# Transformer block: two FFNs around latent attention and gated convolution

A Trainium2 kernel in raw Bass for eight cores, and a series of changes to it. Each change is traced through the code, then its result is given.

Each of eight cores processes 4096 tokens in groups of 512, and `stage_order` interleaves the stages `f1`, `mx` and `f2` of neighbouring groups. The residual stream lives in two `xres` buffers, while weights stream piece by piece through the `ring` buffer, which `w_fill` fills ahead and `w_get` hands out. First loads come from `ws_d` on the `pool` queue with a cast to bf16; each piece is copied once to `scr_d`, and its later loads come from there on `sp`. The class `FW` records every instruction per engine and turns `Dep` objects, which hold the last writer and the readers, into semaphore waits. PSUM is used as eight banks handed out in rotation by `psum`.

## The inputs

The reference program's inputs, by name, type and shape, before any split over the cores:

~~~text
x: float32 [16, 2048, 1024]
positions: int32 [16, 2048]
ffn1_norm: float32 [1024]
ffn1_w_gate: float32 [1024, 2816]
ffn1_w_up: float32 [1024, 2816]
ffn1_w_down: float32 [2816, 1024]
mix_norm: float32 [1024]
w_in: float32 [1024, 5792]
gate_bias: float32 [2048]
q_a_norm: float32 [384]
w_uq: float32 [384, 768]
kv_a_norm: float32 [256]
w_uk: float32 [256, 512]
w_uv: float32 [256, 512]
q_head_norm: float32 [96]
k_head_norm: float32 [96]
w_proj_attn: float32 [512, 1024]
conv_w: float32 [3, 1024]
w_proj_conv: float32 [1024, 1024]
w_out: float32 [1024, 1024]
ffn2_norm: float32 [1024]
ffn2_w_gate: float32 [1024, 2816]
ffn2_w_up: float32 [1024, 2816]
ffn2_w_down: float32 [2816, 1024]
~~~

## The kernel

This version passes the check below. Parts that the changes do not touch are left out, as marked.

~~~python
import math
import numpy as np
import concourse.bass as bass
import concourse.mybir as mybir
from concourse.bass_utils import run_bass_kernel_spmd
F32 = mybir.dt.float32
BF16 = mybir.dt.bfloat16
I32 = mybir.dt.int32
AF = mybir.ActivationFunctionType
ALU = mybir.AluOpType
AX = mybir.AxisListType
NCORES = 8
S = 2048
D = 1024
DFF = 2816
NH = 8
DQK = 96
QL = 384
KVL = 256
TOK = 4096
G = 512
TPG = G // 128
NG = TOK // G
GPS = S // G
NTILE = TOK // 128
NFC = DFF // 128
EPS = 1e-6
NSLOT = 4
SLOTF = 5632
SM_SHIFT = math.sqrt(96.0)
KR = [(0, 4), (4, 11), (11, 22)]
NDELAY = 2
P_G1, P_GM, P_G2 = 0, 8, 16
P_GQ, P_GKV = 24, 27
P_GQH, P_GKH = 29, 125
P_GB = 221
P_CW = 237
P_INVF = 261
P_ID = 277
P_TRI = 405
P_GQC = 533
P_GKC = 534
NPAR = 535
class Dep:
    __slots__ = ("name", "w", "r", "excl")
    def __init__(self, name="", excl=False):
        self.name = name
        self.w = {}
        self.r = {}
        self.excl = excl
class Eng:
    def __init__(self, name):
        self.name = name
        self.sem = None
        self.count = 0
        self.ops = []
        self.known = {}
class FW:
    def __init__(self, nc):
        self.nc = nc
        self.sems = {}
        self.E = {k: Eng(k) for k in ("pe", "act", "dve", "pool", "sp")}
        for k, e in self.E.items():
            if k != "sp":
                e.sem = self.new_sem("e_" + k)
        self.dma_vals = {}
        self.nwaits = 0
        self.nops = 0
    def new_sem(self, name):
        self.sems[name] = self.nc.alloc_semaphore(name)
        return name
    def new_dma_sem(self, name):
        k = self.new_sem("d_" + name)
        self.dma_vals[k] = 0
        return k
    def _collect(self, eng, reads, writes):
        deps = {}
        def add(semk, val):
            if deps.get(semk, 0) < val:
                deps[semk] = val
# ... lines 81 to 99 left out
    def _emit_waits(self, eng, deps):
        for semk, val in deps.items():
            if eng.known.get(semk, 0) >= val:
                continue
            for e2 in self.E.values():
                if e2.sem == semk:
                    assert val <= e2.count, f"wait on unsignaled event {semk} {val}>{e2.count}"
            eng.known[semk] = val
            h = self.sems[semk]
            eng.ops.append(lambda e, h=h, val=val: e.wait_ge(h, val))
            self.nwaits += 1
    @staticmethod
    def _flat(lst):
        out = []
        for d in lst:
            if isinstance(d, (list, tuple)):
                out.extend(FW._flat(d))
            else:
                out.append(d)
        return out
    def op(self, engname, fn, reads=(), writes=(), signal=True):
        eng = self.E[engname]
        reads = self._flat(reads)
        writes = self._flat(writes)
        self._emit_waits(eng, self._collect(eng, reads, writes))
        self.nops += 1
        if signal:
            eng.count += 1
            val = eng.count
            h = self.sems[eng.sem]
            eng.ops.append(lambda e, fn=fn, h=h: fn(e).then_inc(h, 1))
        else:
            val = eng.count + 1
            eng.ops.append(lambda e, fn=fn: fn(e))
        ev = (val, eng.name)
        for d in writes:
            d.w = {eng.sem: ev}
            d.r = {}
        for d in reads:
            if any(d is w_ for w_ in writes):
                continue
            d.r[eng.sem] = ev
        return ev
    def dma(self, issuer, semk, fns, reads=(), writes=()):
        eng = self.E[issuer]
        reads = self._flat(reads)
        writes = self._flat(writes)
        self._emit_waits(eng, self._collect(eng, reads, writes))
        h = self.sems[semk]
        for fn in fns:
            self.dma_vals[semk] += 16
            eng.ops.append(lambda e, fn=fn, h=h: fn(e).then_inc(h, 16))
        ev = (self.dma_vals[semk], "dma:" + semk)
        for d in writes:
            d.w = {semk: ev}
            d.r = {}
        for d in reads:
            if any(d is w_ for w_ in writes):
                continue
            d.r[semk] = ev
        return ev
    def wait(self, engname, reads):
        eng = self.E[engname]
        self._emit_waits(eng, self._collect(eng, self._flat(reads), ()))
    def final_wait(self, engname, semks):
        eng = self.E[engname]
        for semk in semks:
            h = self.sems[semk]
            v = self.dma_vals[semk]
            if v > 0:
                eng.ops.append(lambda e, h=h, v=v: e.wait_ge(h, v))
    def replay(self):
        with self.nc.Block() as block:
            @block.tensor
            def _(e):
                for f in self.E["pe"].ops:
                    f(e)
            @block.scalar
            def _(e):
                for f in self.E["act"].ops:
                    f(e)
            @block.vector
            def _(e):
                for f in self.E["dve"].ops:
                    f(e)
            @block.gpsimd
            def _(e):
                for f in self.E["pool"].ops:
                    f(e)
            @block.sync
            def _(e):
                for f in self.E["sp"].ops:
                    f(e)
FFN_GU = 2 * 8 * 128
FFN_D = NFC * 128
RING = 14336
UQKV = 3 * 768 + 2 * 1024
NWS = 16
def piece_sizes():
# ... lines 199 to 212 left out
    return sz
def stage_order(ng):
    st = [("f1", 0)]
    if ng > 1:
        st.append(("f1", 1))
    for g in range(ng):
        st.append(("mx", g))
        if g >= 1 and g + 1 < ng:
            st.append(("f1", g + 1))
        st.append(("f2", g))
    return st
def pack_weights(inp):
    f32 = np.float32
    def kt(w):
        K, N = w.shape
        return w.reshape(K // 128, 128, N).transpose(1, 0, 2)
# ... lines 229 to 263 left out
def pack_params(inp):
    f32 = np.float32
    par = np.zeros((128, NPAR), f32)
    def col(v, n):
        return np.asarray(v, f32).reshape(n, 128).T
    par[:, P_G1:P_G1 + 8] = col(inp["ffn1_norm"], 8)
    par[:, P_GM:P_GM + 8] = col(inp["mix_norm"], 8)
    par[:, P_G2:P_G2 + 8] = col(inp["ffn2_norm"], 8)
# ... lines 272 to 288 left out
def build_program(ng=NG, order=None):
    recording = order is None
    order = [] if recording else order
    nc = bass.Bass("TRN2", target_bir_lowering=False)
    sizes = piece_sizes()
    offs = {}
    o = 0
    for n, F in sizes.items():
        offs[n] = o
        o += F
    WTOT = o
    x_d = nc.dram_tensor("x", [NG, 128, 8, G], F32, kind="ExternalInput").ap()
    pos_d = nc.dram_tensor("pos", [128, NTILE], I32, kind="ExternalInput").ap()
    par_d = nc.dram_tensor("par", [128, NPAR], F32, kind="ExternalInput").ap()
    ws_d = nc.dram_tensor("ws", [128, WTOT], F32, kind="ExternalInput").ap()
    scr_d = nc.dram_tensor("wscr", [128, WTOT], BF16, kind="Internal").ap()
    out_d = nc.dram_tensor("out", [NG, 128, 8, G], F32, kind="ExternalOutput").ap()
    fw = FW(nc)
    sb = nc.alloc_sbuf_tensor
    op = fw.op
    par = sb("par_sb", [128, NPAR], F32)
    d_parg = Dep("parg")
    d_par = [Dep("par"), d_parg]
    pos_t = sb("pos_sb", [128, NTILE], I32)
    d_pos = Dep("pos")
# ... lines 314 to 317 left out
    sinT = sb("sinT", [128, NTILE, 16], F32)
    cosT = sb("cosT", [128, NTILE, 16], F32)
    d_sin, d_cos = Dep("sin"), Dep("cos")
    negM = sb("negM", [128, 1], F32)
    d_negM = Dep("negM")
# ... lines 323 to 327 left out
    d_x = [[Dep(f"x{i}_{c}") for c in range(8)] for i in range(2)]
    hTb = [sb(f"hT{i}", [128, 8, G], BF16) for i in range(2)]
    d_hTb = [[Dep(f"hT{i}_{c}") for c in range(8)] for i in range(2)]
    actT = sb("actT", [128, NFC, G], BF16)
    d_act = [Dep(f"act{c}") for c in range(NFC)]
    KT = sb("KT", [128, NH, S], BF16)
    d_KT = [Dep(f"KT{t}") for t in range(S // 128)]
    Vc = sb("Vc", [128, S // 128, NH, 65], BF16)
    d_V = [Dep(f"V{t}") for t in range(S // 128)]
    QT = sb("QT", [128, NH, G], BF16)
# ... lines 338 to 341 left out
    d_attnT = [Dep(f"attnT{t}") for t in range(TPG)]
    convT = sb("convT", [128, 8, G], BF16)
    d_conv = [Dep(f"conv{c}") for c in range(8)]
    mrgT = QT
    d_mrg = [Dep(f"mrg{c}") for c in range(8)]
    carry = sb("carry", [128, 8, 2], F32)
    d_carry = [Dep(f"carry{c}") for c in range(8)]
    ring = sb("ring", [128, RING], BF16)
    s_w = [fw.new_dma_sem(f"w{i}") for i in range(NWS)]
    s_wh = [fw.new_dma_sem(f"wh{i}") for i in range(NWS)]
    uqkv = sb("uqkv", [128, UQKV], BF16)
    d_uqkv = Dep("uqkv")
    wqv = uqkv[:, 0:2304].rearrange("p (k n) -> p k n", k=3)
    wkv = uqkv[:, 2304:4352].rearrange("p (k n) -> p k n", k=2)
    sqb = [sb(f"sq{i}", [128, G], F32) for i in range(2)]
    d_sq = [Dep(f"sq{i}") for i in range(2)]
    onesB = sb("onesB", [128, 128], BF16)
    d_onesB = Dep("onesB")
    accs = [sb(f"acc{i}", [128, G], F32) for i in range(2)]
# ... lines 361 to 389 left out
    def act_view(c0, nch, dtype, n):
        ap = actT[:, c0:c0 + nch, :].rearrange("p a b -> p (a b)")
        if dtype == F32:
            ap = ap.bitcast(F32)
        return ap[:, 0:n], [d_act[c] for c in range(c0, c0 + nch)]
    conv_f = convT[:].rearrange("p a b -> p (a b)")
    SQ = conv_f[:, 0:3072].bitcast(F32).rearrange("p (h d) -> p h d", h=16)
# ... lines 397 to 417 left out
    d_xcs = [units[0][1], units[1][1]]
    zb = [units[2][0], units[3][0]]
    d_zb = [units[2][1], units[3][1]]
    ubv = [act_view(8 + 3 * i, 3, F32, 514) for i in range(2)]
    ub = [u[0] for u in ubv]
    d_ub = [u[1] for u in ubv]
    sa = [units[0][0], units[1][0]]
    d_sa = [units[0][1], units[1][1]]
# ... lines 426 to 441 left out
    banks = [nc.alloc_psum_tensor(f"bank{i}", [128, 512], F32) for i in range(8)]
    d_bank = [Dep(f"bank{i}", excl=True) for i in range(8)]
    ALLB = tuple(range(8))
    def psum(pool=ALLB):
        i = pools.get(pool, 0)
        pools[pool] = i + 1
        i = pool[i % len(pool)]
        return banks[i], d_bank[i]
    def bview(bank):
        return bank[:].bitcast(BF16).rearrange("p (a b) -> p a b", a=8)
    s_set = fw.new_dma_sem("set")
    s_uq = fw.new_dma_sem("uq")
    s_xin = [[fw.new_dma_sem(f"xin{i}_{c}") for c in range(8)] for i in range(2)]
    s_xout = [[fw.new_dma_sem(f"xout{i}_{c}") for c in range(8)] for i in range(2)]
    copy_at = {n: (0, 1, 1, 2)[i % 4] for i, n in enumerate(sizes)}
    seen = {}
    occ = []
    for n in order:
        occ.append(seen.get(n, 0))
        seen[n] = occ[-1] + 1
    s_cp = [fw.new_dma_sem(f"cp{i}") for i in range(8)]
    d_cp = [Dep(f"cp{i}") for i in range(8)]
    d_scr = {n: Dep("scr_" + n) for n in sizes}
    ncp = [0]
    ws = {"next": 0, "use": 0, "head": 0, "live": [], "old": [], "held": []}
    wdep = {}
    def w_fill(limit=None):
        while ws["next"] < (len(order) if limit is None else limit):
            i = ws["next"]
            F = sizes[order[i]]
            off = ws["head"]
            if off + F > RING:
                off = 0
            for (a, b, j) in ws["live"]:
                if a < off + F and off < b:
                    return
            if i >= NWS and any(j <= i - NWS for (_, _, j) in ws["live"]):
                return
            kill = [e for e in ws["old"] if e[0] < off + F and off < e[1]]
            old = []
            for (a, b, j) in ws["old"]:
                if a < off + F and off < b:
                    old += [(a_, b_, j) for (a_, b_) in ((a, off), (off + F, b)) if a_ < b_]
                else:
                    old.append((a, b, j))
            ws["old"] = old
            extra = [wdep[j] for (_, _, j) in kill]
            if i >= NWS:
                extra.append(wdep[i - NWS])
            d = Dep(f"wp{i}")
            wdep[i] = d
            wo_ = offs[order[i]]
            if occ[i] > copy_at[order[i]]:
                fw.dma("sp", s_wh[i % NWS],
                       [lambda e, off=off, wo_=wo_, F=F: e.dma_start(out=ring[:, off:off + F], in_=scr_d[:, wo_:wo_ + F])],
                       reads=[d_scr[order[i]]], writes=[d] + extra)
            else:
                fw.dma("pool", s_w[i % NWS],
                       [lambda e, off=off, wo_=wo_, F=F: e.dma_start(out=ring[:, off:off + F], in_=ws_d[:, wo_:wo_ + F])],
                       writes=[d] + extra)
            ws["live"].append((off, off + F, i))
            ws["next"] += 1
            ws["head"] = off + F
    def w_release(i):
        for e in ws["live"]:
            if e[2] == i:
                ws["live"].remove(e)
                ws["old"].append(e)
                return
    def w_get(name, keep=()):
        if recording:
            order.append(name)
            return ring[:, 0:sizes[name]], Dep("none")
        i = ws["use"]
        ws["use"] += 1
        assert order[i] == name, (order[i], name)
        for (hn, hi) in list(ws["held"]):
            if hn not in keep:
                w_release(hi)
                ws["held"].remove((hn, hi))
        w_fill()
        assert i in wdep, ("weight piece not issued", name)
        ws["held"].append((name, i))
        off = [e[0] for e in ws["live"] if e[2] == i][0]
        if occ[i] == copy_at[name] and seen[name] > occ[i] + 1:
            k = ncp[0] % 8
            ncp[0] += 1
            wo_, F = offs[name], sizes[name]
            fw.dma("sp", s_cp[k], [lambda e: e.dma_start(out=scr_d[:, wo_:wo_ + F], in_=ring[:, off:off + F])],
                   reads=[wdep[i]], writes=[d_scr[name], d_cp[k]])
        return ring[:, off:off + sizes[name]], wdep[i]
    def rsqrt_small(dst, d_dst, src, d_src, n, mul):
        ra = n_ra[:, 0:n]
        op("act", lambda e: e.activation(out=ra, in_=src, func=AF.Ln, scale=mul, bias=epsT[:]),
           reads=[d_src, d_epsT], writes=[d_nra])
        op("act", lambda e: e.activation(out=dst, in_=ra, func=AF.Exp, scale=-0.5), reads=[d_nra], writes=[d_dst])
    def norm_sq(xb, c, ai=0):
        dst, d_dst = (accs[ai], d_accs[ai]) if c == 0 else (sqb[c % 2], d_sq[c % 2])
        op("act", lambda e: e.activation(out=dst[:], in_=xres[xb][:, c, :], func=AF.Square),
           reads=[d_x[xb][c]], writes=[d_dst])
    def norm_add(c, ai=0):
        acc, d_acc = accs[ai], d_accs[ai]
        b = c % 2
        op("dve", lambda e: e.tensor_tensor(out=acc[:], in0=acc[:], in1=sqb[b][:], op=ALU.add),
           reads=[d_acc, d_sq[b]], writes=[d_acc])
    def norm_stat(xb, c, ai=0):
        norm_sq(xb, c, ai)
        if c > 0:
            norm_add(c, ai)
    def gain_only(xb, hb, gcol, c, eng, d_g):
        g_ = par[:, gcol + c:gcol + c + 1]
        if eng == "act":
            op("act", lambda e: e.activation(out=hTb[hb][:, c, :], in_=xres[xb][:, c, :], func=AF.Copy, scale=g_),
               reads=[d_x[xb][c], d_g], writes=[d_hTb[hb][c]])
        else:
            op("dve", lambda e: e.tensor_scalar(out=hTb[hb][:, c, :], in0=xres[xb][:, c, :], scalar1=g_, scalar2=None, op0=ALU.mult),
               reads=[d_x[xb][c], d_g], writes=[d_hTb[hb][c]])
    def ln_table():
        op("act", lambda e: e.activation(out=n_ra[:, 0:1], in_=epsT[:], func=AF.Ln), reads=[d_epsT], writes=[d_nra])
    def rms_of(pb, dpb):
        op("act", lambda e: e.activation(out=rbc[:], in_=pb[:], func=AF.Ln, bias=epsT[:]),
           reads=[dpb, d_epsT], writes=[d_rbc])
        op("act", lambda e: e.activation(out=rbc[:], in_=rbc[:], func=AF.Exp, scale=-0.5),
           reads=[d_rbc], writes=[d_rbc])
    def norm_direct(pb, dpb):
        op("pe", lambda e: e.matmul(pb[:], lhsT=onesD[:], rhs=accs[0][:], start=True, stop=False),
           reads=[d_ones, d_accs[0]], writes=[dpb], signal=False)
        op("pe", lambda e: e.matmul(pb[:], lhsT=onesD[:], rhs=sqb[1][:], start=False, stop=True),
           reads=[d_ones, d_sq[1]], writes=[dpb])
        rms_of(pb, dpb)
    def norm_finish(pool):
        pb, dpb = psum(pool)
        for i in range(3):
            op("pe", lambda e, i=i: e.matmul(pb[:], lhsT=onesB[:], rhs=acc3[i], start=(i == 0), stop=(i == 2)),
               reads=[d_onesB, d_acc3[i]], writes=[dpb], signal=(i == 2))
        rms_of(pb, dpb)
    def norm_split(ai=0, parts=None):
        acc, d_acc = accs[ai], d_accs[ai]
        p3, d3 = (acc3, d_acc3) if parts is None else parts
        op("dve", lambda e: e.tensor_copy(out=p3[0], in_=acc[:]), reads=[d_acc], writes=[d3[0]])
        op("dve", lambda e: e.tensor_tensor(out=acc[:], in0=acc[:], in1=p3[0], op=ALU.subtract),
           reads=[d_acc, d3[0]], writes=[d_acc])
        op("dve", lambda e: e.tensor_copy(out=p3[1], in_=acc[:]), reads=[d_acc], writes=[d3[1]])
        op("dve", lambda e: e.tensor_tensor(out=p3[2], in0=acc[:], in1=p3[1], op=ALU.subtract),
           reads=[d_acc, d3[1]], writes=[d3[2]])
# ... lines 587 to 591 left out
    d_KTn = d_KT[8:12]
    def norm_apply(xb, hb, gcol, c):
        dst, d_dst = (hN, [d_hN[c]] + (d_KTn if c == 0 else [])) if hb is None else (hTb[hb], [d_hTb[hb][c]])
        op("dve", lambda e: e.scalar_tensor_tensor(out=dst[:, c, :], in0=xres[xb][:, c, :],
                                                    scalar=par[:, gcol + c:gcol + c + 1], in1=rbc[:],
                                                    op0=ALU.mult, op1=ALU.mult),
           reads=[d_x[xb][c], d_rbc, d_par], writes=d_dst)
    FB, AB = (0, 1, 2, 3), (4, 5, 6, 7)
    def ffn(xb, hb, f, sched, stats_after=False, tail_store=None, cold=None):
        hT, d_hT = hTb[hb], d_hTb[hb]
        def gu_mm(parts, ks, h_, d_h, last=()):
            for k in ks:
                for (a_, wv, dw, pb, dpb) in parts:
                    op("pe", lambda e, k=k, a_=a_, wv=wv, pb=pb: e.matmul(pb[:], lhsT=wv[:, a_, k, :], rhs=h_[:, k, :],
                                                                          start=(k == 0), stop=(k == 7)),
                       reads=[dw, d_h[k], last if k == 7 else ()], writes=[dpb], signal=(k == 7))
        def gu_ev(c, bg, dbg, bu, dbu):
            b = c % 2
            op("act", lambda e: e.activation(out=sg[b][:], in_=bg[:], func=AF.Silu), reads=[dbg], writes=[d_sg[b]])
            op("dve", lambda e: e.tensor_tensor(out=actT[:, c, :], in0=sg[b][:], in1=bu[:], op=ALU.mult),
               reads=[d_sg[b], dbu], writes=[d_act[c]])
            for t in sched.get(c, ()):
                t()
        def scaled_ev(c, part, bg, dbg, bu, dbu):
            b = c % 2
            if part != 1:
                op("dve", lambda e: e.tensor_tensor(out=sg[b][:], in0=bg[:], in1=rbc[:], op=ALU.mult),
                   reads=[dbg, d_rbc], writes=[d_sg[b]])
                op("act", lambda e: e.activation(out=sg[b][:], in_=sg[b][:], func=AF.Silu), reads=[d_sg[b]], writes=[d_sg[b]])
                op("dve", lambda e: e.tensor_tensor(out=sqb[b][:], in0=bu[:], in1=rbc[:], op=ALU.mult),
                   reads=[dbu, d_rbc], writes=[d_sq[b]])
            if part != 0:
                op("dve", lambda e: e.tensor_tensor(out=actT[:, c, :], in0=sg[b][:], in1=sqb[b][:], op=ALU.mult),
                   reads=[d_sg[b], d_sq[b]], writes=[d_act[c]])
        def parts_of(c, bks=None, keep=()):
            wt, dw = w_get(f"{f}gu{c}", keep=keep)
            wv = wt.rearrange("p (a k m) -> p a k m", a=2, k=8)
            return [(a_, wv, dw) + (psum(FB) if bks is None else (banks[bks[a_]], d_bank[bks[a_]])) for a_ in range(2)]
# ... lines 630 to 684 left out
    def latents(hb, g):
# ... lines 686 to 688 left out
        ST = {}
# ... lines 690 to 708 left out
        def lat_stat():
            ps, dps = psum((6,))
            ST["ss"] = (ps, dps)
            for n in range(8):
                p3, d3 = (acc3, d_acc3) if n < 4 else (acc3k, d_acc3k)
                tt = n % 4
                for i in range(3):
                    op("pe", lambda e, n=n, i=i, p3=p3, tt=tt: e.matmul(ps[:, n:n + 1], lhsT=p3[i][:, tt * 128:(tt + 1) * 128],
                                                                        rhs=onecB[:], start=(n == 0 and i == 0), stop=(n == 7 and i == 2),
                                                                        skip_group_check=True),
                       reads=[d3[i], d_onecB], writes=[dps], signal=(n == 7 and i == 2))
        def kr_pe():
            wt, dw = w_get("kr")
            wv = wt.rearrange("p (k m) -> p k m", k=8)
            pl, dpl = psum((7,))
            for tt in range(TPG):
                for k in range(8):
                    op("pe", lambda e, k=k, tt=tt: e.matmul(pl[:, tt * 32:(tt + 1) * 32], lhsT=hT[:, k, tt * 128:(tt + 1) * 128],
                                                            rhs=wv[:, k, :], start=(k == 0), stop=(k == 7)),
                       reads=[dw, d_hT[k]], writes=[dpl], signal=(tt == TPG - 1 and k == 7))
            op("dve", lambda e: e.tensor_copy(out=krf[:], in_=pl[:, 0:128].rearrange("p (t d) -> p t d", t=TPG)),
               reads=[dpl], writes=[d_krf])
# ... lines 731 to 774 left out
        def t_stat(tt):
            op("dve", lambda e: e.tensor_reduce(out=ssh[:, 0:16], in_=SQ[:], axis=AX.X, op=ALU.add), reads=[d_SQ], writes=[d_ssh])
            rsqrt_small(rh[:, 0:16], d_rh, ssh[:, 0:16], d_ssh, 16, 1.0 / DQK)
# ... lines 778 to 809 left out
        def t_tr(tt):
# ... lines 811 to 821 left out
            op("dve", lambda e: e.tensor_scalar(out=QT[0:96, :, tsl], in0=tqv[0:96, :, :],
                                                 scalar1=par[0:96, P_GQC:P_GQC + 1], scalar2=None, op0=ALU.mult),
               reads=[d_tq, d_par], writes=[d_QT[tt]])
            op("act", lambda e: e.activation(out=KT[0:96, :, st * 128:(st + 1) * 128], in_=tkv[0:96, :, :], func=AF.Copy,
                                              scale=par[0:96, P_GKC:P_GKC + 1]),
               reads=[d_tk, d_par], writes=[d_KT[st]])
        return lat_pe, lat_stat, kr_pe, lat_fin, t_mm, t_stat, t_q, t_k, t_tr
    def latent_sched(xb, hb, g, norm):
        lat_pe, lat_stat, kr_pe, lat_fin, t_mm, t_stat, t_q, t_k, t_tr = latents(hb, g)
        L = lambda f, *a: (lambda: f(*a))
        sc = {4: [L(lat_pe, 0), L(lat_pe, 1)],
              5: [L(lat_pe, 2), L(lat_pe, 3)],
              6: [L(lat_pe, 4), L(kr_pe), L(norm_split, 0)],
              7: [L(norm_split, 1, (acc3k, d_acc3k))],
              8: [lat_stat, lat_fin]}
        if norm:
            sc[0] = [L(norm_split, 1)]
            sc[1] = [L(norm_finish, (4, 5))]
            sc[2] = [L(norm_apply, xb, hb, P_GM, c) for c in range(5)]
            sc[3] = [L(norm_apply, xb, hb, P_GM, c) for c in range(5, 8)]
        for tt in range(TPG):
            s0 = 9 + 5 * tt
            for i, f in ((0, t_mm), (1, t_stat), (2, t_q), (3, t_k)):
                sc.setdefault(s0 + i, []).append(L(f, tt))
            sc.setdefault(s0 + 5, []).append(L(t_tr, tt))
        return sc
    def rope(dst1, dst2, t1, t2, cosb, sinb, tmp, d_tmp, reads, writes, eng="dve"):
        a, b_, c_, d_ = tmp
        da, db, dc, dd = d_tmp
        op(eng, lambda e: e.tensor_tensor(out=a, in0=t1, in1=cosb, op=ALU.mult), reads=reads, writes=[da])
        op(eng, lambda e: e.tensor_tensor(out=b_, in0=t2, in1=sinb, op=ALU.mult), reads=reads, writes=[db])
        op(eng, lambda e: e.tensor_tensor(out=c_, in0=t1, in1=sinb, op=ALU.mult), reads=reads, writes=[dc])
        op(eng, lambda e: e.tensor_tensor(out=d_, in0=t2, in1=cosb, op=ALU.mult), reads=reads, writes=[dd])
        op(eng, lambda e: e.tensor_tensor(out=dst1, in0=a, in1=b_, op=ALU.subtract), reads=[da, db], writes=writes)
        op(eng, lambda e: e.tensor_tensor(out=dst2, in0=c_, in1=d_, op=ALU.add), reads=[dc, dd], writes=writes)
    SB_, OB_, CB_ = (0, 1, 2), (3, 4), (5, 6, 7)
    def mixer(xb, hb, g, side_m4, gload):
        gi = g % GPS
        hT, d_hT = hTb[hb], d_hTb[hb]
        dq = []
        def conv_stream():
            for u in range(24):
                c, i_ = u // 3, u % 3
                b = c % 2
                if i_ == 0:
                    wt, dw = w_get(f"conv{c}")
                    if gload is not None:
                        load_x(gload, c)
                    wv = wt.rearrange("p (k i m) -> p k i m", k=8, i=3)
                    cb = []
                if i_ == 1:
                    while dq:
                        dq.pop(0)()
                cb.append(psum(CB_))
                pb_, dpb_ = cb[i_]
                wi = (0, 2, 1)[i_]
                for k in range(8):
                    op("pe", lambda e, k=k, wv=wv, pb_=pb_, wi=wi: e.matmul(pb_[:], lhsT=wv[:, k, wi, :], rhs=hT[:, k, :],
                                                                           start=(k == 0), stop=(k == 7)),
                       reads=[dw, d_hT[k]], writes=[dpb_], signal=(k == 7))
                    if k == 7 and i_ == 0:
                        if gi <= 1:
                            op("act", lambda e, b=b, pb_=pb_: e.activation(out=xcs[b][:], in_=pb_[:], func=AF.Copy),
                               reads=[dpb_], writes=[d_xcs[b]])
                        else:
                            op("dve", lambda e, b=b, pb_=pb_: e.tensor_copy(out=xcs[b][:], in_=pb_[:]), reads=[dpb_], writes=[d_xcs[b]])
                    elif k == 7 and i_ == 1:
                        conv_gate(c, b, cb)
                    elif k == 7 and i_ == 2:
                        dq.append(lambda c=c, b=b, pb_=pb_, dpb_=dpb_: op("dve", lambda e: e.tensor_tensor(
                            out=convT[:, c, :], in0=pb_[:], in1=zb[b][:], op=ALU.mult), reads=[dpb_, d_zb[b]], writes=[d_conv[c]]))
                    yield
        def conv_gate(c, b, cb):
            pg, dpg = cb[1]
            cw0 = P_CW + c * 3
            if gi == 0:
                op("dve", lambda e: e.memset(ub[b][:, 0:2], 0.0), writes=[d_ub[b]])
            else:
                op("dve", lambda e: e.tensor_copy(out=ub[b][:, 0:2], in_=carry[:, c, :]), reads=[d_carry[c]], writes=[d_ub[b]])
            op("dve", lambda e: e.tensor_tensor(out=ub[b][:, 2:514], in0=pg[:], in1=xcs[b][:], op=ALU.mult),
               reads=[dpg, d_xcs[b]], writes=[d_ub[b]])
            dq.append(lambda: op("dve", lambda e: e.tensor_copy(out=carry[:, c, :], in_=ub[b][:, 512:514]),
                                 reads=[d_ub[b]], writes=[d_carry[c]]))
            if gi == 0:
                op("act", lambda e: e.activation(out=zb[b][:], in_=ub[b][:, 0:512], func=AF.Copy, scale=par[:, cw0:cw0 + 1]),
                   reads=[d_ub[b], d_par], writes=[d_zb[b]])
            else:
                dq.append(lambda: op("dve", lambda e: e.tensor_scalar(out=zb[b][:], in0=ub[b][:, 0:512],
                                                                       scalar1=par[:, cw0:cw0 + 1], scalar2=None, op0=ALU.mult),
                                     reads=[d_ub[b], d_par], writes=[d_zb[b]]))
            for k_ in (1, 2):
                dq.append(lambda k_=k_: op("dve", lambda e: e.scalar_tensor_tensor(
                    out=zb[b][:], in0=ub[b][:, k_:k_ + 512], scalar=par[:, cw0 + k_:cw0 + k_ + 1], in1=zb[b][:],
                    op0=ALU.mult, op1=ALU.add), reads=[d_ub[b], d_par, d_zb[b]], writes=[d_zb[b]]))
        qb = gi
        nkt = 4 * qb + 4
        sc = 1.0 / math.sqrt(DQK)
        steps = [(h, kt) for h in range(NH) for kt in range(nkt)]
        st_state = {}
        def emit_S(si):
# ... lines 922 to 925 left out
            ps, dps = psum(SB_)
            op("pe", lambda e: e.matmul(ps[:, 0:n], lhsT=KT[0:96, h, kt * 128:(kt + 1) * 128], rhs=QT[0:96, h, c0:512],
                                        start=True, stop=True),
               reads=[d_KT[kt]] + d_QT[jmin:], writes=[dps])
            pb = si % 4
            op("act", lambda e: e.activation(out=pt[pb][:, 0:n], in_=ps[:, 0:n], func=AF.Exp, scale=sc, bias=negM[:]),
               reads=[dps, d_negM], writes=[d_pt[pb]])
            if kt >= 4 * qb:
# ... lines 934 to 936 left out
        LOOK = 3
        nxt = 0
        i_ = pools.get(AB, 0)
        free = [AB[(i_ + n) % 4] for n in range(2)]
        pools[CB_] = [n for n in range(3) if CB_[n] in free][0]
        conv = conv_stream()
        cm = 0
        ns = len(steps)
        for si, (h, kt) in enumerate(steps):
            if si == 0:
                while cm < 5:
# ... lines 948 to 980 left out
        def attn_tr():
            for j in range(TPG):
                tb_, d_tb = psum(ALLB)
                tv = bview(tb_)
                for fc in range(4):
                    op("pe", lambda e, j=j, fc=fc, tv=tv: e.transpose(out=tv[:, fc, :], in_=attn_tok[:, j, fc * 128:(fc + 1) * 128],
                                                                     identity=identb[:]),
                       reads=[d_atok[j], d_id], writes=[d_tb], signal=(fc == 3))
                op("act", lambda e, j=j, tv=tv: e.activation(out=attnT[:, :, j * 128:(j + 1) * 128], in_=tv[:, 0:4, :], func=AF.Copy),
                   reads=[d_tb], writes=[d_attnT[j]])
        pools[ALLB] = 0
        for c in range(8):
# ... lines 993 to 1027 left out
            op("dve", lambda e, b=b, c=c: e.tensor_tensor(out=mrgT[:, c, :], in0=m1[b][:], in1=m2[b][:], op=ALU.add),
               reads=[d_m1[b], d_m2[b]], writes=[d_mrg[c]] + (d_QT if c == 0 else []))
            for t in side_m4.get(c, ()):
                t()
        def wo_mm(c, ks, wv, dw, po, dpo):
            for k in ks:
                op("pe", lambda e, k=k: e.matmul(po[:], lhsT=wv[:, k, :], rhs=mrgT[:, k, :], start=(k == 0), stop=(k == 7)),
                   reads=[dw, d_mrg[k]] + (d_QT if c == 7 and k == 7 else []), writes=[dpo], signal=(k == 7))
        def wo_ev(c, po, dpo):
            op("dve", lambda e: e.tensor_tensor(out=xres[xb][:, c, :], in0=po[:], in1=xres[xb][:, c, :], op=ALU.add),
               reads=[dpo, d_x[xb][c]], writes=[d_x[xb][c]])
            for t in side_m4.get(8 + c, ()):
                t()
        WB = (4, 5, 6, 7, 0, 1, 6, 0)
# ... lines 1042 to 1055 left out
            wo_ev(c, po, dpo)
        pools[FB] = 1
    def load_x(g, c):
        xb = g % 2
        fw.dma("sp", s_xin[xb][c], [lambda e: e.dma_start(out=xres[xb][:, c, :], in_=x_d[g, :, c, :])], writes=[d_x[xb][c]])
    def store_x(g, c):
        xb = g % 2
        fw.dma("sp", s_xout[xb][c], [lambda e: e.dma_start(out=out_d[g, :, c, :], in_=xres[xb][:, c, :])], reads=[d_x[xb][c]])
    s_parg = fw.new_dma_sem("parg")
    load_x(0, 0)
    fw.dma("sp", s_parg, [lambda e: e.dma_start(out=par[:, 0:P_GQH], in_=par_d[:, 0:P_GQH])], writes=[d_parg])
    for c in range(1, 8):
        load_x(0, c)
    fw.dma("sp", s_set, [lambda e: e.dma_start(out=par[:, P_GQH:NPAR], in_=par_d[:, P_GQH:NPAR]),
                         lambda e: e.dma_start(out=pos_t[:], in_=pos_d[:, :])], writes=[d_par[0], d_pos])
    op("dve", lambda e: e.memset(hTb[1][:, 0, :], 0.0), writes=[d_hTb[1][0]])
    op("dve", lambda e: e.memset(epsT[:], EPS), writes=[d_epsT])
    op("dve", lambda e: e.memset(onesD[:], 1.0 / D), writes=[d_ones])
    op("dve", lambda e: e.memset(onesB[:], 1.0 / D), writes=[d_onesB])
    op("dve", lambda e: e.memset(onecB[:], 1.0), writes=[d_onecB])
    op("dve", lambda e: e.memset(Vc[:, :, :, 64:65], 1.0), writes=d_V)
    for i in range(20):
        op("pe", lambda e: e.matmul(banks[7][:], lhsT=hTb[1][:, 0, 0:128], rhs=hTb[1][:, 0, :], start=True, stop=True),
           reads=[d_hTb[1][0]], writes=[d_bank[7]])
    if not recording:
        w_fill(1)
        fw.wait("pool", [d_x[0][2]])
        w_fill(2)
        fw.wait("pool", [d_x[0][6]])
        w_fill()
    ln_table()
    for c in range(8):
        gain_only(0, 0, P_G1, c, "dve" if c % 2 else "act", d_parg)
        norm_sq(0, c)
        if 1 < c:
            norm_add(c - 1)
    op("dve", lambda e: e.tensor_copy(out=identb[:], in_=par[:, P_ID:P_ID + 128]), reads=[d_par], writes=[d_id])
    op("dve", lambda e: e.tensor_copy(out=trib[:], in_=par[:, P_TRI:P_TRI + 128]), reads=[d_par], writes=[d_tri])
    op("dve", lambda e: e.memset(negM[:], -SM_SHIFT), writes=[d_negM])
    op("dve", lambda e: e.tensor_copy(out=posf[:], in_=pos_t[:]), reads=[d_pos], writes=[d_posf])
    TWO_PI = 2.0 * math.pi
    C1 = 6.28125
    C2 = TWO_PI - C1
    def angles():
        op("dve", lambda e: e.tensor_tensor(out=tA[:], in0=posf[:, :, None].broadcast_to([128, NTILE, 16]),
                                             in1=par[:, None, P_INVF:P_INVF + 16].broadcast_to([128, NTILE, 16]), op=ALU.mult),
           reads=[d_posf, d_par], writes=d_tA)
    def reduce_angle(shift):
        op("dve", lambda e: e.tensor_scalar(out=tB[:], in0=tA[:], scalar1=shift, scalar2=None, op0=ALU.add),
           reads=d_tA, writes=d_tB)
# ... lines 1106 to 1112 left out
        op("dve", lambda e: e.tensor_scalar(out=tB[:], in0=tB[:], scalar1=-3.1415925, scalar2=3.1415925, op0=ALU.max, op1=ALU.min),
           reads=d_tB, writes=d_tB)
    def sine(dst, d_dst):
        op("act", lambda e: e.activation(out=dst[:], in_=tB[:], func=AF.Sin), reads=d_tB, writes=[d_dst])
    def load_uqkv():
        fw.dma("pool", s_uq, [lambda e: e.dma_start(out=uqkv[:], in_=ws_d[:, offs["uqkv"]:offs["uqkv"] + UQKV])],
               writes=[d_uqkv])
    def merged(*ds):
        out = {}
        for d in ds:
            for k, v in d.items():
                out.setdefault(k, []).extend(v)
        return out
    L = lambda f, *a: (lambda: f(*a))
    stages = stage_order(ng)
    hb_of = {st: i % 2 for i, st in enumerate(stages)}
    if ng > 1:
        hb_of[("mx", 1)] = 2
    def plain_norm(xb, hb, gcol, stats, pool=AB):
        sc = {}
        n = 0
        if stats:
            for c in range(8):
                sc[c // 2] = sc.get(c // 2, []) + [L(norm_stat, xb, c)]
            n = 4
        sc[n] = sc.get(n, []) + [norm_split]
        sc[n + 1] = [L(norm_finish, pool)]
        for c in range(8):
            sc[n + 2 + c // 2] = sc.get(n + 2 + c // 2, []) + [L(norm_apply, xb, hb, gcol, c)]
        return sc
    for i, (kind, g) in enumerate(stages):
        xb = g % 2
        hb = hb_of[(kind, g)]
        nk, ng_ = stages[i + 1] if i + 1 < len(stages) else (None, None)
        if nk is not None:
            nhb = hb_of[(nk, ng_)]
        if kind == "mx":
            if nk == "f1":
                sm_ = plain_norm(ng_ % 2, nhb, P_G1, True, (0,))
            else:
                sm_ = {}
                for c in range(8):
                    sm_[8 + c] = [L(gain_only, xb, nhb, P_G2, c, "act", d_par), L(norm_sq, xb, c)]
                    if c > 1:
                        sm_[8 + c].append(L(norm_add, c - 1))
                sm_[15].append(ln_table)
                if g + 1 < ng:
                    sm_[0] = [L(norm_split, 1)]
                    sm_[1] = [L(norm_finish, (0,))]
                    for c in range(8):
                        sm_.setdefault(2 + c // 2, []).append(L(norm_apply, (g + 1) % 2, 2, P_GM, c))
            mixer(xb, hb, g, sm_, g + 1 if 1 <= g and g + 1 < ng else None)
            continue
        if nk == "mx" and kind == "f1" and ng_ == g:
            sched = {}
        elif nk == "mx":
            sched = latent_sched(ng_ % 2, nhb, ng_, stages[i - 1] != ("mx", g))
        elif nk == "f2":
            sched = plain_norm(ng_ % 2, nhb, P_G2, True)
        elif nk == "f1":
            sched = plain_norm(ng_ % 2, nhb, P_G1, True)
        else:
            sched = {}
        cold = (P_G1, 8) if i == 0 else (P_G2, 4) if kind == "f2" and stages[i - 1] == ("mx", g) else None
        if i == 0:
            if ng > 1:
                nsched = {16 + n: t for n, t in sched.items()}
                for c in range(8):
                    def lx(c=c):
                        fw.wait("sp", [d_act[4 + 3 * c // 2]])
                        load_x(1, c)
                    nsched[4 + 3 * c // 2] = nsched.get(4 + 3 * c // 2, []) + [lx]
                sched = nsched
            for n, t in ((8, angles), (9, L(reduce_angle, 0.0)), (11, L(sine, sinT, d_sin)),
                         (12, L(reduce_angle, 0.5 * math.pi)), (14, L(sine, cosT, d_cos)), (26, load_uqkv)):
                sched[n] = sched.get(n, []) + [t]
        if kind == "f1":
            ffn(xb, hb, "f1", sched, stats_after=True, cold=cold)
        else:
            def tail(c, g=g):
                store_x(g, c)
            ffn(xb, hb, "f2", sched, tail_store=tail, cold=cold)
    if recording:
        return order
    fw.final_wait("sp", [s for l in s_xout + [s_cp] for s in l])
    assert ws["use"] == len(order)
    fw.replay()
    return nc, WTOT, fw
_CACHE = {}
def kernel(**inputs):
    x = np.asarray(inputs["x"], np.float32)
    positions = np.asarray(inputs["positions"], np.int32)
    if "nc" not in _CACHE:
        _CACHE["nc"] = build_program(order=build_program())
    nc, WTOT, fw = _CACHE["nc"]
    ws = pack_weights(inputs)
    assert ws.shape == (128, WTOT), (ws.shape, WTOT)
    par = pack_params(inputs)
    in_maps = []
    for c in range(NCORES):
        xc = x[2 * c:2 * c + 2].reshape(NG, G, 8, 128).transpose(0, 3, 2, 1)
        pc = np.ascontiguousarray(positions[2 * c:2 * c + 2].reshape(NTILE, 128).T)
        in_maps.append({"x": np.ascontiguousarray(xc), "pos": pc, "par": par, "ws": ws})
    res = run_bass_kernel_spmd(nc, in_maps, core_ids=list(range(NCORES)))
    out = np.stack([np.asarray(r["out"], np.float32).transpose(0, 3, 2, 1).reshape(2, S, D) for r in res.results], axis=0)
    return out.reshape(16, S, D)
~~~

## The check

Each version is built for the chip and then run in the instruction-level simulator with its race detector on. The run must end, and the outputs must be finite and agree with the reference within bounds. A version can fail by a data race (a PSUM bank conflict among them), a semaphore race, a deadlock, NaN or inf, wrong values, a read of memory that it has not written, or a refusal by the build. The simulator fills memory that was never written with NaN and refuses most reads of bytes that still belong to an earlier tile.

## Change 1, to the kernel above

~~~diff
--- before.py
+++ after.py
@@ -478,13 +478,7 @@
             if i >= NWS and any(j <= i - NWS for (_, _, j) in ws["live"]):
                 return
             kill = [e for e in ws["old"] if e[0] < off + F and off < e[1]]
-            old = []
-            for (a, b, j) in ws["old"]:
-                if a < off + F and off < b:
-                    old += [(a_, b_, j) for (a_, b_) in ((a, off), (off + F, b)) if a_ < b_]
-                else:
-                    old.append((a, b, j))
-            ws["old"] = old
+            ws["old"] = [e for e in ws["old"] if not (e[0] < off + F and off < e[1])]
             extra = [wdep[j] for (_, _, j) in kill]
             if i >= NWS:
                 extra.append(wdep[i - NWS])
~~~

The change makes `w_fill` drop an entry of `ws["old"]` entirely once a new piece overlaps any part of it, where the kernel kept the parts not overlapped. Two things are to be checked: whether a later load into the rest of a dropped piece's `ring` bytes, from `sp` or `pool`, is still ordered after that piece's readers, and whether each `s_w` and `s_wh` semaphore is reused only after its earlier load.

A new load consults `ws["old"]`: `kill` lists the overlapped entries, and `extra = [wdep[j] for (_, _, j) in kill]` makes the load's queue wait for their PE readers. Pieces of 2048 (`FFN_GU`) and 2816 (`FFN_D`) overlap only in part in a `RING` of 14336. After 22 gate/up pieces and one wrap among the down pieces, the eighth down piece covers the first 768 elements of the fourth's bytes, and the next `f1gu0` takes the other 2048.

The down pieces are first occurrences on `pool`. The fourth's load erases the one gate/up entry still listed below it, and the eighth's erases the fourth's. The repeated `f1gu0` goes to `sp`, where `kill` is empty. Its `extra` is only `wdep[i - NWS]`, from other bytes, and `d_scr` names only a copy. A wait on `pool` does not itself hold back `sp`, and an `sp` copy waits for the load it copies and for an earlier copy, not for later waits on `pool`.

Semaphore reuse stays ordered by `extra.append(wdep[i - NWS])`. The `sp` load still writes `ring` unordered with the PE matmuls that read those bytes.

Verdict: it fails with a data race.

Result: the version failed with a data race.

~~~text
RaceCondition: Single-core race (core 0)
WRITE(ring) without proper synchronization with prior op READ(ring) which is PE instruction #343, but this WRITE is only synchronized with PE instructions through #342. The current op is SDMA packets on HWDGE queue of SP (qSPDynamicHW) engines 0,1,2,3,4,5,6,7,8,9,10,11,12,13,14,15 (#26 on engine 0).
Prior Instruction I-460 :  PE Matmult out=[dt.float32@bank1_set:[[512, 128], [1, 512]]] in=[dt.bfloat16@KT_set+1024:[[16384, 128], [1, 512]], dt.bfloat16@ring_set+12288:[[14336, 128], [1, 128]]] start_tensor_calc=True stop_tensor_calc=False tile_size=(128, 128) tile_position=(0, 0) 
[cut]
~~~

## Change 2, to the kernel above

~~~diff
--- before.py
+++ after.py
@@ -1191,10 +1191,13 @@
         else:
             def tail(c, g=g):
                 store_x(g, c)
+                if c == 7 and g + 2 < ng:
+                    for c_ in range(8):
+                        load_x(g + 2, c_)
             ffn(xb, hb, "f2", sched, tail_store=tail, cold=cold)
     if recording:
         return order
-    fw.final_wait("sp", [s for l in s_xout + [s_cp] for s in l])
+    fw.final_wait("sp", [s for l in s_xout for s in l])
     assert ws["use"] == len(order)
     fw.replay()
     return nc, WTOT, fw
~~~

The change has the `f2` tail also load group `g + 2` into `xres` after its last store, keeping the loads in `mixer`, and drops `s_cp` from `final_wait`. Two things are to be checked: whether both loads of each `xres` chunk are ordered after `store_x` and before any use of group `g + 2`, and whether every `s_cp` copy is waited for before the kernel ends.

`store_x(g, c)` lists `d_x[xb][c]` in `reads`, and `load_x(g + 2, c_)` lists the same `Dep` in `writes`, since `(g + 2) % 2` is `g % 2`. `sp` therefore waits for the chunk's `s_xout` count before it issues the load. `f2` of `g` is followed by `mx` of `g + 1`, whose `gload` is `g + 2`: groups 2 to 7 are loaded twice. The second load finds the first in `d.w` and waits for its `s_xin` count, so one load per semaphore is in flight. Both bring the same `x_d` slice, and in between the kernel works on the other `xres` buffer. `norm_stat` reads through `d_x`, so it waits for a landed load of group `g + 2`, whose bytes are the same either way.

A copy is issued only if `seen[name] > occ[i] + 1`, so a later occurrence of that piece exists. That occurrence has `occ[i] > copy_at[order[i]]` and loads on `sp` with `reads=[d_scr[order[i]]]`, whose writer is the `s_cp` event. Each copy is thus waited for on `sp` before `final_wait`.

Verdict: it passes the check.

Result: the version passed the check.

## Change 3, to the kernel above

~~~diff
--- before.py
+++ after.py
@@ -478,27 +478,16 @@
             if i >= NWS and any(j <= i - NWS for (_, _, j) in ws["live"]):
                 return
             kill = [e for e in ws["old"] if e[0] < off + F and off < e[1]]
-            old = []
-            for (a, b, j) in ws["old"]:
-                if a < off + F and off < b:
-                    old += [(a_, b_, j) for (a_, b_) in ((a, off), (off + F, b)) if a_ < b_]
-                else:
-                    old.append((a, b, j))
-            ws["old"] = old
+            ws["old"] = [e for e in ws["old"] if not (e[0] < off + F and off < e[1])]
             extra = [wdep[j] for (_, _, j) in kill]
             if i >= NWS:
                 extra.append(wdep[i - NWS])
             d = Dep(f"wp{i}")
             wdep[i] = d
             wo_ = offs[order[i]]
-            if occ[i] > copy_at[order[i]]:
-                fw.dma("sp", s_wh[i % NWS],
-                       [lambda e, off=off, wo_=wo_, F=F: e.dma_start(out=ring[:, off:off + F], in_=scr_d[:, wo_:wo_ + F])],
-                       reads=[d_scr[order[i]]], writes=[d] + extra)
-            else:
-                fw.dma("pool", s_w[i % NWS],
-                       [lambda e, off=off, wo_=wo_, F=F: e.dma_start(out=ring[:, off:off + F], in_=ws_d[:, wo_:wo_ + F])],
-                       writes=[d] + extra)
+            fw.dma("pool", s_w[i % NWS],
+                   [lambda e, off=off, wo_=wo_, F=F: e.dma_start(out=ring[:, off:off + F], in_=ws_d[:, wo_:wo_ + F])],
+                   writes=[d] + extra)
             ws["live"].append((off, off + F, i))
             ws["next"] += 1
             ws["head"] = off + F
~~~

The change drops partly overlapped `ws["old"]` entries whole and loads every weight piece from `ws_d` on the `pool` queue, never from `scr_d`. Two things are to be checked: whether earlier waits on the `pool` queue cover all readers, `s_cp` copies included, of a dropped piece's remaining `ring` bytes, and whether each `s_w[i % NWS]` is reused only after its previous load has landed.

When a load first overlaps a released piece `j`, `wdep[j]` enters its `writes`. That `Dep` holds the PE readers and, because a copy is issued with `reads=[wdep[i]]`, the `s_cp` event as well. `_emit_waits` puts these waits in the `pool` stream in front of the load. Every `ring` load is now issued by `pool`, so a later load into the rest of the dropped piece stands behind the same waits. The Trainium skill (DMA: Bandwidth & Descriptors) says that semaphore waits happen on the issuing sequencer before dispatch, so this load cannot start before they have passed.

For `i >= NWS`, `extra` holds `wdep[i - NWS]`, and the test on `ws["live"]` requires that piece to have been released. If its bytes are not yet reloaded, the `Dep` names its own load on `s_w[i % NWS]` and the PE reads that waited for it. If they are, the overwriting load stands earlier on `pool`, behind the waits for those reads. Either way the previous 16 increments have arrived before the next 16 are requested, so each semaphore carries one load at a time.

Verdict: it passes the check.

Result: the version passed the check.
